# A change to a kernel

A Trainium2 kernel in raw Bass. Each change is traced through the code before it is run; then its result is given, and at the end why.

## The inputs

From the reference program:

~~~python
D_MODEL = 1024
BATCH = 1
SEQ = 128
DEPTH = 2
DEC_BATCH = 1
DEC_SEQ = 256
PAST_LEN = 128
GRID_W = 64
BRANCH_W = 512
N_BRANCH = 4
H_A = 4
DH_A = 128
MLSTM_CHUNK = 128
H_B = 8
DH_B = 64
NA_ROWS = 8
NA_COLS = 16
NA_QCB = 16
NA_KSPAN = 32
H_C = 8
KV_C = 2
DH_C = 64
SWA_WINDOW = 128
SWA_BLK = 128
H_D = 4
DH_D = 64
QBLK = 128
N_GROUPS = 4
EXP_PER_GROUP = 4
N_EXPERTS = N_GROUPS * EXP_PER_GROUP
TOP_K_INNER = 2
D_EXPERT = 256
ROPE_BASE = 10000.0
EPS = 1e-6
IN_SPLITS = (H_A * DH_A, H_A * DH_A, H_A * DH_A, H_A * DH_A, 2 * H_A, 2 * H_A,
             H_B * DH_B, H_B * DH_B, H_B * DH_B,
             H_C * DH_C, KV_C * DH_C, KV_C * DH_C,
             H_D * 2 * DH_D, H_D * 2 * DH_D, H_D * 2 * DH_D,
             N_BRANCH * D_MODEL)
N_IN = sum(IN_SPLITS)
kernel_name = 'hybrid_diffusion_trunk_step'
F32 = jnp.float32
~~~

The reference program's inputs, by name, type and shape:

~~~text
x_prompt: float32 [1, 128, 1024]
x_sample: float32 [1, 256, 1024]
cache_nat_k: float32 [1, 2, 128, 8, 64]
cache_nat_v: float32 [1, 2, 128, 8, 64]
cache_swa_k: float32 [1, 2, 128, 2, 64]
cache_swa_v: float32 [1, 2, 128, 2, 64]
cache_diff_k: float32 [1, 2, 128, 4, 128]
cache_diff_v: float32 [1, 2, 128, 4, 128]
state_mlstm_C: float32 [1, 2, 2, 4, 128, 128]
state_mlstm_n: float32 [1, 2, 2, 4, 128]
state_mlstm_m: float32 [1, 2, 2, 4]
c: float32 [1, 1024]
c_ctx: float32 [1024]
norm_mix: float32 [2, 1024]
norm_ffn: float32 [2, 1024]
norm_final: float32 [1024]
w_mod: float32 [2, 1024, 6144]
b_mod: float32 [2, 6144]
w_in: float32 [2, 1024, 10000]
mlstm_i_bias: float32 [2, 2, 4]
mlstm_f_bias: float32 [2, 2, 4]
mlstm_norm: float32 [2, 512]
nat_rpb: float32 [2, 8, 15, 31]
swa_sink: float32 [2, 8]
diff_lq1: float32 [2, 64]
diff_lk1: float32 [2, 64]
diff_lq2: float32 [2, 64]
diff_lk2: float32 [2, 64]
diff_subln: float32 [2, 128]
w_branch: float32 [2, 4, 512, 1024]
w_out: float32 [2, 1024, 1024]
router_group: float32 [2, 1024, 4]
router_expert: float32 [2, 1024, 16]
w_exp_gate: float32 [2, 16, 1024, 256]
w_exp_up: float32 [2, 16, 1024, 256]
w_exp_down: float32 [2, 16, 256, 1024]
~~~

## The kernel

This version passes the check below. Parts that the changes do not touch are left out, as marked.

~~~python
from contextlib import ExitStack
import numpy as np
import concourse.bass as bass
from concourse import mybir
F32 = mybir.dt.float32
F32R = mybir.dt.float32r
ALU = mybir.AluOpType
ACT = mybir.ActivationFunctionType
AX = mybir.AxisListType.X
P = 128
D = 1024
DEPTH = 2
T_LAT, T_CTX, PAST = 256, 128, 128
TILES = (T_LAT + T_CTX) // P
# ... lines 15 to 20 left out
KD = D // P
EPS = 1e-6
NEG = -1e30
CHUNKS = [("proj", s, 512, 4) for s in ("Aq", "Ak", "Av", "Ao", "Cq")]
# ... lines 25 to 30 left out
CHUNK_NO = {c[1] if c[0] == "proj" else c[:2]: i for i, c in enumerate(CHUNKS)}
GEMM = []
for _c, (_kind, _arg, _w, _nu) in enumerate(CHUNKS):
    GEMM += [(_c, _i, _nu) for _i in range(_nu)]
NG = len(GEMM)
FIRST_UNIT = {}
# ... lines 37 to 39 left out
LAST_UNIT = {c: FIRST_UNIT[c] + CHUNKS[c][3] - 1 for c in FIRST_UNIT}
GRP = 4
NT = GRP + (TILES * P - GRP) // P
OVER = NT - GRP
UNITS = [(_e, _u) for _e in (0, 1) for _u in range(4)] + [(0, 4), (0, 5)]
# ... lines 45 to 50 left out
UT = len(UNITS)
NMOD = 6 * KD
MQ = 4
# ... lines 54 to 57 left out
AU = [(ty, t, j) for ty in "BCD" for t in range(TILES) for j in range(4)]
ROPE = [("C", "q", 0), ("C", "q", 1), ("C", "k", 0), ("C", "k", 2), ("C", "k", 1),
        ("D", "q", 0), ("D", "q", 1), ("D", "k", 0), ("D", "k", 1)]
# ... lines 61 to 66 stand in the diff
        after[g] += steps
    put(0, ("dma", "stateC"))
# ... lines 69 to 100 left out
    for at, r in zip(ROPE_AFTER, ROPE):
# ... lines 102 to 125 left out
    for c in range(4):
        put(FIRST_UNIT[CHUNK_NO["branch", (3, 1)]], ("mt", c))
# ... lines 128 to 136 stand in the diff
    branch3 = steps.index(("gemm", FIRST_UNIT[CHUNK_NO["branch", (3, 0)]]))
    assert d_done < NG
# ... lines 139 to 145 stand in the diff
assert set(TP_NO) == set(TP)
STREAM = [s for s in SCHEDULE if s[0] in ("mod", "gemm")]
NU = len(STREAM) + GRP * UT
RAW = 6
# ... lines 150 to 158 stand in the diff
_o = 0
# ... lines 160 to 163 left out
class Signal:
    def __init__(self, handle, name, per_layer, unit=1, credit=0):
        self.handle, self.name, self.per_layer, self.unit, self.credit, self.n = handle, name, per_layer, unit, credit, 0
    def of(self, instruction):
        instruction.then_inc(self.handle, self.unit)
        self.n += 1
    def at(self, layer, index):
        return self.handle, self.value(layer, index)
# ... lines 172 to 178 stand in the diff
        def sb(name, shape, dt=F32):
            return ctx.enter_context(nc.sbuf_tensor(name, shape, dt))
        signals = {}
        def sg(name, unit=1, credit=0):
            h = ctx.enter_context(nc.semaphore(name))
            signals[name] = Signal(h, name, counts.get(name, 1000), unit, credit)
            return signals[name]
        raw = sb("raw", [P, RAW, 1024])
# ... lines 187 to 190 left out
        bhi0_at = (nc.sbuf_base + 31) // 32 * 32
# ... lines 192 to 200 left out
        qT = sb("qT", [P, 4, TILES * P])
        kT_at = (nc.sbuf_base + 31) // 32 * 32
        kT = sb("kT", [P, 4, TILES * P + PAST])
        ehi = nc.alloc_sbuf_tensor_at("ehi", [P, 2, TILES * P], F32R, offset=kT_at)
# ... lines 205 to 210 stand in the diff
        vc = sb("vc", [P, 512])
# ... lines 212 to 220 left out
        pcol = sb("pcol", [P, PCOLS])
        prow = sb("prow", [P, PROWS])
# ... lines 223 to 228 stand in the diff
        tri = sb("tri", [P, 2, P])
# ... lines 230 to 257 left out
        mrow = kdup[:, 0].rearrange("p a b n -> p (a b n)")
# ... lines 259 to 267 left out
        gact = sig[:, :, :].rearrange("p t n -> p (t n)")[:, TILES * DEXP:].rearrange("p (t n) -> p t n", t=TILES)
# ... lines 269 to 274 stand in the diff
        G = ctx.enter_context(nc.psum_tensor("G", [P, 3, 512], F32))
        S = ctx.enter_context(nc.psum_tensor("S", [P, 2, 512], F32))
        T = ctx.enter_context(nc.psum_tensor("T", [P, 2, 512], F32))
        O = ctx.enter_context(nc.psum_tensor("O", [P, 512], F32))
        w_in = [sg(f"w_in{i}", 16) for i in range(RAW)]
        w_more = [sg(f"w_more{i}", 16) for i in range(RING - RAW)]
# ... lines 281 to 284 left out
        ev_act = sg("ev_act")
# ... lines 286 to 291 stand in the diff
        hf_dve, hh_act, hl_dve = sg("hf_dve"), sg("hh_act"), sg("hl_dve")
# ... lines 293 to 299 stand in the diff
        mc_act, ct_dve, m_out = sg("mc_act"), sg("ct_dve"), sg("m_out", 16)
        ct_in = sg("ct_in", 16)
# ... lines 302 to 308 stand in the diff
        to_pe, th_act, tl_dve = sg("to_pe"), sg("th_act"), sg("tl_dve")
        lam_dve, lam_act = sg("lam_dve"), sg("lam_act")
        gt_pe, gr_act, g_out, g_in = sg("gt_pe"), sg("gr_act"), sg("g_out", 16), sg("g_in", 16)
        mt_pe, mh_act, ml_dve = sg("mt_pe"), sg("mh_act"), sg("ml_dve")
# ... lines 313 to 324 left out
        layer_end = sg("layer_end", credit=1)
# ... lines 326 to 338 left out
        def unit_done(g):
            c, i, n = GEMM[g]
            if i == n - 1:
                return tile_pe, TILES * c + TILES - 1
            return unit_pe, g - c
        def evacuated(c, t):
            if CHUNKS[c][0] in ("proj", "gate"):
                return ev_act, TILES * sum(CHUNKS[i][0] in ("proj", "gate") for i in range(c)) + t
            return ev_dve, TILES * sum(CHUNKS[i][0] not in ("proj", "gate") for i in range(c)) + t
# ... lines 348 to 358 left out
        def load_bias(act, l, b):
# ... lines 360 to 363 left out
            else:
                for m in range(2):
# ... lines 366 to 372 stand in the diff
            gl, el = rt[:, :, 0:4], rt[:, :, 4:20]
# ... lines 374 to 386 left out
            two, size, tiles, base, first, diff, slot = (rw[:, 1, 60:64], rw[:, 0, 60:64], rw[:, 0, 64:68], rw[:, 0, 68:72],
# ... lines 388 to 393 left out
            for t in range(TILES):
                ins = V.tensor_scalar(sel[:, t, :], order[:, 4 + NT:4 + NT + P], cum[:, t, 0:1], gsel[:, t, 0:1],
                                      ALU.is_equal, ALU.mult)
            sel_dve.of(ins)
            prod = rw[:, :, 32:48].rearrange("p t (g e) -> p t g e", g=4)
            for t in range(TILES):
                own(tt(prod[:, t], el[:, t].rearrange("p (g e) -> p g e", g=4),
                       gsel[:, t].unsqueeze(2).to_broadcast([P, 4, 4]), ALU.mult))
# ... lines 402 to 414 left out
            own(tt(sel2, sel2, b4(rw[:, :, 4:5]), ALU.mult))
# ... lines 416 to 421 stand in the diff
            own(V.tensor_scalar(tiles, tiles, 128.0, None, ALU.mult))
# ... lines 423 to 445 left out
        def _(sp):
            rows = a["tokens"]
            for dst, src in ((ident[:, :], a["ident"]), (tri[:, :, :], a["tri"]), (cmask[:, :, :], a["cmask"]),
# ... lines 449 to 454 stand in the diff
                gs = [None if s[0] == "mod" else s[1] for s in STREAM]
                def released(p):
# ... lines 457 to 463 stand in the diff
                    w_in[p % RAW].of(sp.dma_start(raw[:, p % RAW, :], a["units"][bass.ds(l * NU + p, 1), :, :]
# ... lines 465 to 467 left out
                for p in range(RAW):
                    released(p - RAW)
# ... lines 470 to 487 stand in the diff
                    elif s == ("experts",):
                        def expert_load(n, block):
                            r = n % RING
                            w = w_more[r] if r < RAW else w_in[r - RAW]
                            w.of(sp.dma_start(
                                expert_raw(n), a["units"][bass.ds(block + (l * NU + len(STREAM) + n % RAW), 1), :, :]
# ... lines 494 to 510 stand in the diff
                        def next_block(i, k, block):
                            for n in range(k * RAW, (k + 1) * RAW):
                                sp.wait_ge(*e_lo.in_tile(l, i, UT, n))
# ... lines 514 to 529 left out
            sp.wait_ge(layer_end.handle, DEPTH + 1)
            sp.dma_start(yacc[:, 0, :], a["norm_final"].partition_broadcast(P)).then_inc(fin_gain_in, 16)
            for t in range(TILES):
                sp.wait_ge(fin_y_dve, t + 1)
                sp.dma_start(out["tokens"][t], xn[:, t, :]).then_inc(fin_out, 16)
            sp.wait_ge(fin_out, 16 * TILES)
            for s, n in ((kv_out["B"], 2), (kv_out["C"], 2), (kv_out["D"], 2), (m_out, 6), (x_saved, 1), (g_out, 2)):
                sp.wait_ge(s.handle, 16 * n * DEPTH)
        @block.gpsimd
        def _(pool):
# ... lines 540 to 544 left out
            pool.memset(dummy[:, 0:1], 0.0).then_inc(lo_done.handle, RAW)
            pool.memset(dummy[:, 9:10], 0.0).then_inc(e_unit.handle, RAW)
            pool.memset(dummy[:, 10:11], 0.0).then_inc(e_lo.handle, RAW)
# ... lines 548 to 554 stand in the diff
                chain = [0]
                def need(s, i):
                    pool.wait_ge(s.handle, s.value(l, i))
                def own(ins):
                    pool_ord.of(ins)
                    chain[0] += 1
                    pool.wait_ge(*pool_ord.at(l, chain[0] - 1))
                def carry(c=0):
                    nc.gpsimd.tensor_tensor(dummy[:, c:c + 1], ones[:, 0:1], ones[:, 0:1], ALU.mult)
                def split(g):
                    pool.wait_ge(*hi_done.at(l, g))
                    k = g % CONV
                    lo_done.of(nc.gpsimd.tensor_tensor(wlo[:, k, :], raw[:, POS_OF[g] % RAW, :], whi[:, k, :].bitcast(F32),
                                                       ALU.subtract))
# ... lines 569 to 571 left out
                    return nc.gpsimd.tensor_tensor(dst, dst, cval[:, 0, 0:width], ALU.pow)
# ... lines 573 to 586 stand in the diff
# ... lines 587 to 643 left out
                    elif s == ("experts",):
# ... lines 645 to 647 left out
                        def rows_out(i):
# ... lines 649 to 651 left out
                            pool.wait_ge(y_out.handle, y_out.value(l, 0) + i * 16)
                            yo_free.of(nc.gpsimd.tensor_tensor(dummy[:, 12:13], ones[:, 0:1], ones[:, 0:1], ALU.mult))
                        def rows_in(i):
# ... lines 655 to 660 stand in the diff
# ... lines 661 to 676 left out
            nc.gpsimd.tensor_scalar(st[:, 0:3], st[:, 0:3], 1.0 / D, EPS, ALU.mult, ALU.add).then_inc(fin_rstd_pool, 1)
# ... lines 678 to 680 left out
        def _(act):
# ... lines 682 to 687 stand in the diff
                    act.wait_ge(s.handle, s.value(l, i))
                def own(ins):
                    act_ord.of(ins)
                    chain[0] += 1
                    act.wait_ge(*act_ord.at(l, chain[0] - 1))
                def split(g):
                    p = POS_OF[g]
                    w = w_in[p % RAW]
                    act.wait_ge(w.handle, w.value(l, p // RAW))
                    if g >= CONV:
                        need(*unit_done(g - CONV))
# ... lines 699 to 705 stand in the diff
                def rows_high(hf, i):
                    act.wait_ge(*q_t.in_tile(l, i, 2, hf))
# ... lines 708 to 714 left out
                def small_out(i, w):
                    act.wait_ge(*sp_pe.at(l, i))
                    sp_act.of(nc.scalar.activation(prob[0:w, 0, 0, :], O[0:w, 0:384], ACT.Copy))
                for s in SCHEDULE:
# ... lines 719 to 724 stand in the diff
                        for t in range(TILES):
                            if w == 1:
# ... lines 727 to 735 stand in the diff
                                                            .rearrange("p (t n) -> p t n", t=TILES), ACT.Copy))
# ... lines 737 to 745 left out
                    elif s[0] == "gemm":
# ... lines 747 to 751 left out
                        if i == n - 1 and kind in ("proj", "gate"):
                            for t in range(TILES):
# ... lines 754 to 764 left out
                                else:
# ... lines 766 to 768 left out
                                    if t == 0 and arg == "Bq":
                                        act.wait_ge(*rope_dve.at(l, 4))
# ... lines 771 to 811 left out
                    elif s == ("prepare",):
                        act.wait_ge(*par_in.at(l, 2))
                        smh_act.of(nc.scalar.activation(smhi[:, :, :], small[:, :, :], ACT.Copy))
                        act.wait_ge(*lam_dve.at(l, 0))
# ... lines 816 to 824 stand in the diff
# ... lines 825 to 829 left out
                    elif s[0] == "tp":
                        ty, w, j = s[1:]
                        i = TP_NO[ty, w, j]
                        act.wait_ge(*tp_pe.at(l, i))
# ... lines 834 to 890 left out
                    elif s[0] == "pv":
# ... lines 892 to 896 left out
                        else:
                            n = TYPES.index(ty)
                            if u == 12:
                                need(kv_out["B"], 1)
                                act.wait_ge(*rope_dve.at(l, 8))
# ... lines 902 to 904 left out
                    elif s == ("hn", 0):
                        act.wait_ge(*mh_dve.at(l, MU.index((1, 2))))
# ... lines 907 to 921 left out
                    elif s[0] == "mt":
                        c = s[1]
                        act.wait_ge(*mt_pe.at(l, c))
# ... lines 925 to 933 stand in the diff
                        rows_high(1, 0)
                    elif s == ("experts",):
                        def one_tile(i, last):
                            def tanh(e):
                                act.wait_ge(*e_unit.in_tile(l, i, UT, GATED[e]))
# ... lines 939 to 955 left out
                            act.wait_ge(*e_unit.in_tile(l, i, UT, UT - 1))
# ... lines 957 to 962 left out
            act.wait_ge(layer_end.handle, DEPTH + 1)
# ... lines 964 to 967 left out
        def _(pe):
            pe.wait_ge(const_in, 16 * NCONST)
# ... lines 970 to 975 stand in the diff
                    if i > passed.get(s.name, -1):
                        passed[s.name] = i
                        pe.wait_ge(s.handle, s.value(l, i))
                read = {b: None for b in ("S0", "S1", "T0", "T1", "O")}
                def free(*banks):
                    last = {}
                    for b in banks:
                        if read[b] is not None:
                            sgl, i = read[b]
                            last[sgl.name] = (sgl, max(i, last.get(sgl.name, (sgl, i))[1]))
                    for sgl, i in last.values():
                        need(sgl, i)
                def three(dst, st_hi, st_lo, mv_hi, mv_lo, start, stop):
# ... lines 989 to 998 stand in the diff
                        if j % MQ == 0:
                            free("O")
# ... lines 1001 to 1003 left out
                        for k in range(KD):
                            for q in range(MQ):
                                mm = nc.tensor.matmul(O[32 * q:32 * q + 32, c0:c0 + P], cond[:, k, :],
                                                      raw[:, MODPOS[j - MQ + 1 + q] % RAW, k * P:(k + 1) * P],
                                                      start=(k == 0), stop=(k == KD - 1))
# ... lines 1009 to 1022 stand in the diff
                            need(hf_dve, KD + c)
                            free(f"S{c % 2}")
                            for t in range(TILES):
                                mm = nc.tensor.transpose(S[:, c % 2, t * P:(t + 1) * P],
# ... lines 1027 to 1032 stand in the diff
                            free(f"T{c % 2}")
# ... lines 1034 to 1038 left out
                            if w and c:
# ... lines 1040 to 1045 stand in the diff
                        kind, arg, width, _ = CHUNKS[c]
# ... lines 1047 to 1071 left out
                    elif s == ("mgate",) or s == ("route",):
# ... lines 1073 to 1085 left out
                        if w == 16:
                            mg_pe.of(mm)
# ... lines 1088 to 1098 stand in the diff
                        for t in range(TILES):
# ... lines 1100 to 1251 left out
                    elif s[0] == "to":
# ... lines 1253 to 1255 left out
                        for t in range(TILES):
                            mm = nc.tensor.transpose(T[:, j % 2, t * P:(t + 1) * P],
                                                     slot["AD"[i] + "q"][:, t, j * P:(j + 1) * P], ident[:, :])
# ... lines 1259 to 1265 stand in the diff
                        read["T1"] = (gr_act, s[1])
# ... lines 1267 to 1276 left out
                    elif s == ("experts",):
                        def gate_up(i, e, u):
                            n = UNITS.index((e, u))
                            pe.wait_ge(*e_lo.in_tile(l, i, UT, n))
# ... lines 1281 to 1286 left out
                        def down(i, e, f):
                            n = UNITS.index((e, 4 + f))
                            pe.wait_ge(*e_lo.in_tile(l, i, UT, n))
# ... lines 1290 to 1303 left out
                        def turn(i):
                            pe.wait_ge(hs_in.handle, hs_in.value(l, 0) + (i - 1) * 16)
# ... lines 1306 to 1310 left out
                        def one_tile(i, last):
                            pe.wait_ge(*q_lo.in_tile(l, i, 2, 1))
                            for n, (e, u) in enumerate(UNITS):
# ... lines 1314 to 1323 left out
                                if n in TURN_HID:
# ... lines 1325 to 1331 stand in the diff
                        for hf in range(2):
                            for c in range(4):
                                for t in range(TILES):
                                    mm = nc.tensor.matmul((T[:, 1, :], G[:, 2, :])[hf][:, c * P:(c + 1) * P],
                                                          hn[:, t, (4 * hf + c) * P:(4 * hf + c + 1) * P], sel[:, t, :],
                                                          start=(t == 0), stop=(t == TILES - 1))
                            q_t.of(mm)
                        need(gates_dve, 0)
                        for t in range(TILES):
                            mm = nc.tensor.matmul(O[:, 0:GRP], sel[:, t, :], hn[:, t, D:ROW],
                                                  start=(t == 0), stop=(t == TILES - 1))
# ... lines 1343 to 1347 left out
        def _(dve):
# ... lines 1349 to 1353 left out
            nc.vector.tensor_scalar(cond[:, :, :], cond_t, 0.5, None, ALU.mult).then_inc(cond_dve, 1)
            nc.vector.memset(dummy[:, 2:3], 0.0).then_inc(layer_end.handle, 1)
            nc.vector.memset(dummy[:, 4:5], 0.0).then_inc(e_hid.handle, 2)
# ... lines 1357 to 1362 stand in the diff
                    dve.wait_ge(s.handle, s.value(l, i))
                def own(*instructions):
                    for ins in instructions:
                        dve_ord.of(ins)
                        chain[0] += 1
                    dve.wait_ge(*dve_ord.at(l, chain[0] - 1))
                V = nc.vector
                def tt(o, i0, i1, op):
                    return V.tensor_tensor(o, i0, i1, op)
                def heads(ap):
# ... lines 1373 to 1378 stand in the diff
                def rows_low(hf, i):
                    dve.wait_ge(*q_hi.in_tile(l, i, 2, hf))
                    c4 = slice(4 * hf, 4 * hf + 4)
                    q_lo.of(tt(hlo[:, c4, 0:P], (T[:, 1, :], G[:, 2, :])[hf].rearrange("p (c n) -> p c n", c=4),
                               hhi[:, c4, 0:P].bitcast(F32), ALU.subtract))
                for s in SCHEDULE:
                    if s == ("prepare",):
# ... lines 1386 to 1392 left out
                        own(tt(lam[:, 5:6], lam[:, 4:5], row("lam", 0, 1), ALU.subtract))
# ... lines 1394 to 1413 stand in the diff
                        def low(c):
# ... lines 1415 to 1431 left out
                    elif s[0] == "gemm":
# ... lines 1433 to 1446 left out
                        if i == n - 1 and kind == "wout":
                            dve.wait_ge(*g_in.at(l, 1))
                            for t in range(TILES):
                                dve.wait_ge(*tile_pe.at(l, TILES * c + t))
                                if arg == 0:
                                    dve.wait_ge(*x_in.at(l, 0))
                                    dve.wait_ge(*ev_pool.at(l, pooled(CHUNK_NO["branch", (3, 1)], t)))
# ... lines 1454 to 1651 left out
# ... lines 1652 to 1658 stand in the diff
# ... lines 1659 to 1727 left out
def _stream(i):
    units = np.empty((DEPTH, NU, P, 1024), np.float32)
    o = {}
    at = 0
# ... lines 1732 to 1769 left out
def _layout(i):
# ... lines 1771 to 1774 left out
    pcol = np.concatenate([cols(i["norm_mix"]), cols(i["norm_ffn"]), cols(i["b_mod"]),
# ... lines 1776 to 1797 left out
    cond = np.zeros((P, KD, 32), np.float32)
# ... lines 1799 to 1831 left out
~~~

## The check

Each version is built for the chip and then run in the instruction-level simulator with its race detector on. The run must end, and the outputs must be finite and agree with the reference within bounds. A version can fail by a data race, a semaphore race, a deadlock, NaN or inf, wrong values, a read of memory that it has not written, or a refusal by the build. The simulator fills memory that was never written with NaN and refuses most reads of bytes that still belong to an earlier tile. The race detector takes semaphore waits and drains, with what follows from them, as order. Queue order serves between TensorE's matmuls and transposes, except in the row-tile case below; on another engine it does not order a compute instruction's write after an earlier compute instruction's read, whatever the distance. It also counts as data races, when nothing orders them, two engines on one PSUM bank and 32-partition quadrant, reads included; two matmuls from different row tiles of one tiling mode into one bank and quadrant; and two Pool instructions in which different Q7 cores both read or both write the same 16 partitions, the cores being counted from each operand's start partition. A wait on an engine's compute instruction covers its earlier compute instructions. Most reads of SBUF or PSUM bytes last written under another tensor's name are refused, padding included.

## Change 1, to the kernel above

~~~diff
--- before.py
+++ after.py
@@ -61,6 +61,8 @@
 ROPE_AFTER = (20, 21, 22, 22, 23, 43, 45, 47, 49)
 BIASED = [u for u, (ty, t, j) in enumerate(AU) if ty in "BC" and t < 2]
 SMALL = 36
+NEXT = 2 * KD
+assert DEPTH == 2
 def schedule():
     after = {g: [] for g in range(-1, NG)}
     def put(g, *steps):
@@ -128,9 +130,7 @@
     for c in range(4, 8):
         put(FIRST_UNIT[CHUNK_NO["wout", 0]] + 1, ("mt", c))
     put(max(d_done, LAST_UNIT[CHUNK_NO["gate", (3, 0)]]), ("dma", "loadX"))
-    steps = [("mod", j) for j in range(4)] + [("dma", "params")] + [("mod", j) for j in range(4, 8)]
-    steps += [("modv", 0), ("modt", 0)]
-    steps += [("mod", j) for j in range(8, 16)] + [("modv", 1), ("modt", 1), ("dma", "saveX"), ("norm", 0), ("prepare",)]
+    steps = [("dma", "params"), ("dma", "saveX"), ("norm", 0), ("prepare",)]
     for g in range(NG):
         steps.append(("gemm", g))
         steps += after[g]
@@ -139,7 +139,7 @@
     late = [s for s in steps[branch3:] if s in [("to", 1, i) for i in range(4)] or s in (("hn", 1), ("hr", 1)) or
             (s[0] in ("sc", "sn", "pt", "pv") and s[1] >= 24)]
     steps = steps[:branch3] + late + [s for s in steps[branch3:] if s not in late]
-    steps += [("norm", 1), ("route",), ("experts",), ("end",)]
+    steps += [("norm", 1)] + [("mod", j) for j in range(NEXT)] + [("route",), ("experts",), ("end",)]
     return steps
 SCHEDULE = schedule()
 TP_NO = {s[1:]: i for i, s in enumerate(s for s in SCHEDULE if s[0] == "tp")}
@@ -150,9 +150,11 @@
 RING = 2 * RAW
 CONV = 3
 NBLOCK = OVER * UT // RAW
-assert UT % RING == 0 and len(STREAM) % RAW == 0 and NG % CONV == 0 and UT % CONV == 0
+assert UT % RING == 0 and NG % CONV == 0 and UT % CONV == 0
 POS_OF = [p for p, s in enumerate(STREAM) if s[0] == "gemm"]
-MODPOS = [p for p, s in enumerate(STREAM) if s[0] == "mod"]
+MODPOS = {s[1]: p for p, s in enumerate(STREAM) if s[0] == "mod"}
+RINGN = len(STREAM) - NEXT
+assert all(MODPOS[j] == RINGN + j for j in range(NEXT))
 PC_NMIX, PC_NFFN, PC_BMOD, PC_N = 0, KD, 2 * KD, 2 * KD + NMOD
 PCOLS = PC_N + 2 * H_A
 ROWS = {}
@@ -172,7 +174,7 @@
     def in_tile(self, layer, tile, per_tile, index):
         return self.handle, (layer * NT + tile) * per_tile + (index + 1 + self.credit)
     def value(self, layer, index):
-        return (layer * self.per_layer + (index + 1 + self.credit)) * self.unit
+        return layer * (self.per_layer * self.unit) + (index + 1 + self.credit) * self.unit
 def program(nc, a, out, counts):
     ctx = ExitStack()
     with ctx:
@@ -205,6 +207,7 @@
         elo = nc.alloc_sbuf_tensor_at("elo", [P, 2, TILES * P], F32R, offset=kT_at + 4 * 2 * TILES * P)
         hn = nc.alloc_sbuf_tensor_at("hn", [P, TILES, ROW], F32, offset=bhi0_at)
         hs = nc.alloc_sbuf_tensor_at("hs", [P, ROW], F32, offset=bhi0_at + 4 * (TILES + 1) * D)
+        spare = nc.alloc_sbuf_tensor_at("spare", [P, 2, D], F32, offset=bhi0_at + 4 * (TILES + 1) * D)
         yo = nc.alloc_sbuf_tensor_at("yo", [P, D], F32, offset=pB_at)
         h_sorted = nc.dram_tensor("h_sorted", (NT * P, ROW), F32, kind="Internal").ap()
         y_sorted = nc.dram_tensor("y_sorted", (NT * P, D), F32, kind="Internal").ap()
@@ -223,6 +226,7 @@
         cT = sb("cT", [P, 2 * H_A, DH_A])
         modc = sb("modc", [P, 6, KD, 2])
         acol = sb("acol", [P, KD, 2])
+        modn = sb("modn", [P, NEXT, 2])
         cond = sb("cond", [P, KD, 32])
         grow = sb("grow", [16, P])
         ident = sb("ident", [P, P])
@@ -269,6 +273,11 @@
         more = [yacc[:, t, :] for t in range(TILES)]
         more += [pB[:, :, :, :].rearrange("p a t n -> p (a t n)")[:, (1 + i) * D:(2 + i) * D] for i in range(TILES)]
         assert len(more) == RING - RAW
+        kTf, qTf = kT[:, :, :].rearrange("p j n -> p (j n)"), qT[:, :, :].rearrange("p j n -> p (j n)")
+        home = [kTf[:, 0:D], kTf[:, D:2 * D], qTf[:, 0:D], spare[:, 0, :], spare[:, 1, :]]
+        home += [raw[:, r, :] for r in (2, 3, 4, 5, 0, 1)]
+        home += home[0:5]
+        assert len(home) == NEXT
         def row(name, lo=0, hi=None):
             s, e = ROWS[name]
             return prow[:, s + lo:(s + hi if hi is not None else e)]
@@ -286,6 +295,9 @@
         ev_dve = sg("ev_dve")
         ev_pool = sg("ev_pool")
         mod_pe, mod_act, modt_pe, mod_dve = sg("mod_pe"), sg("mod_act"), sg("modt_pe"), sg("mod_dve")
+        nx_in = [sg(f"nx_in{q}", 16, credit=MQ) for q in range(NEXT // MQ)]
+        nx_pe, nx_act, nxt_pe, nx_dve = (sg("nx_pe", credit=NEXT), sg("nx_act", credit=2), sg("nxt_pe", credit=2),
+                                         sg("nx_dve", credit=1))
         par_in, x_saved, x_in = sg("par_in", 16), sg("x_saved", 16), sg("x_in", 16)
         sq_act, rstd_pool, xn_dve, nt_pe = sg("sq_act"), sg("rstd_pool"), sg("xn_dve"), sg("nt_pe")
         xn_act, hl_pool = sg("xn_act"), sg("hl_pool")
@@ -293,7 +305,7 @@
         smh_act, sml_dve = sg("smh_act"), sg("sml_dve")
         mg_pe, mg_dve, ln_act, lf_dve = sg("mg_pe"), sg("mg_dve"), sg("ln_act"), sg("lf_dve")
         mb_pe, cc_dve = sg("mb_pe"), sg("cc_dve")
-        tp_pe, tp_act, rope_dve = sg("tp_pe"), sg("tp_act"), sg("rope_dve")
+        tp_pe, tp_act, rope_dve = sg("tp_pe"), sg("tp_act", 2), sg("rope_dve")
         diag_pool, m1_pe, mmax_dve, mexp_act, ms_dve = (sg("diag_pool"), sg("m1_pe"), sg("mmax_dve"), sg("mexp_act"),
                                                         sg("ms_dve"))
         kw_pool, m2_pe, sT_act, m3_pe, mh_dve = sg("kw_pool"), sg("m2_pe"), sg("sT_act"), sg("m3_pe"), sg("mh_dve")
@@ -302,7 +314,7 @@
         bz_pool = sg("bz_pool")
         keys_in, vals_in, bias_in = sg("keys_in", 16), sg("vals_in", 16), sg("bias_in", 16)
         kv_out = {ty: sg(f"kv_out{ty}", 16) for ty in "BCD"}
-        sc_pe, sa_dve, nm_dve, ex_act, pn_dve = sg("sc_pe"), sg("sa_dve"), sg("nm_dve"), sg("ex_act"), sg("pn_dve")
+        sc_pe, sa_dve, nm_dve, ex_act, pn_dve = sg("sc_pe"), sg("sa_dve", 3), sg("nm_dve"), sg("ex_act"), sg("pn_dve")
         pt_pe, pa_act, pb_dve, pv_pe = sg("pt_pe"), sg("pa_act"), sg("pb_dve"), sg("pv_pe")
         oh_act, ol_dve, yd_act = sg("oh_act"), sg("ol_dve"), sg("yd_act")
         hs_dve, hr_pool, tanh_act, hn_dve = sg("hs_dve"), sg("hr_pool"), sg("tanh_act"), sg("hn_dve")
@@ -366,7 +378,7 @@
                     bias_in.of(act.dma_start(bias[:, m, 0:T_LAT], a["swa_mask"][t]))
         def bias_index(b):
             return b if b < 8 else (9 if b < 12 else 11)
-        def route(dve, need, own, tt, rows_low):
+        def route(dve, need, own, tt, rows_low, next_mods):
             V = nc.vector
             need(rt_pe, 0)
             own(V.tensor_copy(rt[:, :, :], O[:, 0:60].rearrange("p (t n) -> p t n", t=TILES)))
@@ -416,6 +428,7 @@
             own(tt(sel1, sel1, sel2, ALU.add))
             gates_dve.of(tt(hn[:, :, D:ROW], sel1, b4(rw[:, :, 15:16]), ALU.mult))
             rows_low(1)
+            next_mods()
             at = order[:, 4:4 + GRP]
             own(V.tensor_scalar(tiles, size, 128.5, None, ALU.is_gt))
             own(V.scalar_tensor_tensor(tiles, size, 256.5, tiles, ALU.is_gt, ALU.add))
@@ -449,6 +462,13 @@
                              (rope_t[:, :, :], a["rope"]), (cond[:, :, :], a["cond"]),
                              (order[:, :], a["order"]), (x[:, 0, :], rows[0]), (x[:, 1, :], rows[1]), (x[:, 2, :], rows[2])):
                 sp.dma_start(dst, src).then_inc(const_in, 16)
+            def next_mod(j, layer):
+                return sp.dma_start(home[j], a["units"][layer * NU + RINGN + j])
+            for j in range(NEXT):
+                if j in (11, 15):
+                    sp.wait_ge(nx_pe.handle, MQ if j == 11 else 2 * MQ)
+                next_mod(j, 0).then_inc(nx_in[j // MQ].handle, 16)
+            sp.wait_ge(nx_pe.handle, 3 * MQ)
             with sp.Fori(0, DEPTH) as l:
                 def need(s, i):
                     sp.wait_ge(s.handle, s.value(l, i))
@@ -457,7 +477,7 @@
                     if p < 0:
                         sp.wait_ge(*e_lo.in_tile(l, 0, UT, p))
                     elif gs[p] is None:
-                        sp.wait_ge(*mod_pe.at(l, STREAM[p][1]))
+                        sp.wait_ge(*mod_pe.at(l, STREAM[p][1] - NEXT))
                     else:
                         sp.wait_ge(*lo_done.at(l, gs[p]))
                 def load(p):
@@ -470,18 +490,18 @@
                     load(p)
                 p = 0
                 for s in SCHEDULE:
-                    if s[0] in ("mod", "gemm"):
-                        if p + RAW < len(STREAM):
+                    if s[0] in ("mod", "gemm") and p < RINGN:
+                        if p + RAW < RINGN:
                             released(p)
                             load(p + RAW)
                         p += 1
                     elif s == ("dma", "params"):
-                        sp.wait_ge(*layer_end.at(l, -1))
                         par_in.of(sp.dma_start(pcol[:, :], layer_of("pcol").rearrange("a p n -> p (a n)")))
                         par_in.of(sp.dma_start(prow[:, :], layer_of("prow").rearrange("a n -> (a n)").partition_broadcast(P)))
                         par_in.of(sp.dma_start(small[:, :, :], layer_of("small").rearrange("a p k n -> p (a k) n")))
                         sp.wait_ge(const_in, 16 * NCONST)
                     elif s == ("dma", "saveX"):
+                        sp.wait_ge(*layer_end.at(l, -1))
                         x_saved.of(sp.dma_start(a["x_scratch"].rearrange("t p n -> p t n"), x))
                     elif s == ("dma", "stateC"):
                         ct_in.of(sp.dma_start(cT[:, :, :], layer_of("state_C").rearrange("a p h n -> p (a h) n")))
@@ -494,17 +514,32 @@
                                 .rearrange("a p n -> p (a n)")))
                         def block_at(b):
                             return sp.value_load(gidx[0:1, b:b + 1], min_val=0, max_val=GRP * UT - RAW)
+                        def next_layer(j):
+                            nx_in[j // MQ].of(next_mod(j, DEPTH - 1))
+                        need(sc_pe, len(AU) - 1)
+                        for j in range(3):
+                            next_layer(j)
+                        need(*unit_done(LAST_UNIT[CHUNK_NO["branch", (3, 1)]]))
+                        for j in range(3, 5):
+                            next_layer(j)
+                        need(mt_pe, 3)
                         need(kv_out["D"], 1)
-                        sp.wait_ge(*tp_pe.at(l, TP_NO["D", "k", 3]))
-                        sp.wait_ge(*mt_pe.at(l, 3))
                         for n in range(TILES):
                             expert_load(n, 0)
-                        for r in range(RAW):
-                            released(len(STREAM) - RAW + r)
-                            expert_load(RAW + r, RAW)
+                        for j in range(5, 11):
+                            released(max(p for p in range(RINGN) if p % RAW == (2, 3, 4, 5, 0, 1)[j - 5]))
+                            next_layer(j)
+                        need(nx_pe, MQ - 1)
+                        for j in range(11, 15):
+                            next_layer(j)
                         need(nt_pe, 2 * KD - 1)
                         for n in range(TILES, RAW):
                             expert_load(n, 0)
+                        need(nx_pe, 2 * MQ - 1)
+                        next_layer(15)
+                        need(nx_pe, 3 * MQ - 1)
+                        for r in range(RAW):
+                            expert_load(RAW + r, RAW)
                         need(*evacuated(CHUNK_NO["wout", 1], TILES - 1))
                         sp.wait_ge(*g_out.at(l, 1))
                         load_gate(sp, 1)
@@ -548,7 +583,7 @@
             pool.memset(dummy[:, 11:12], 0.0).then_inc(yo_free.handle, 1)
             pool.memset(zeros, 0.0).then_inc(zero_pool, 1)
             pool.wait_ge(zero_pool, 1)
-            pool.wait_ge(mod_pe.handle, 12)
+            pool.wait_ge(nx_pe.handle, NEXT)
             for i in range(NT):
                 pool.dma_start(h_sorted[i * P:(i + 1) * P, :], zeros).then_inc(zero_out, 16)
             with pool.Fori(0, DEPTH) as l:
@@ -573,14 +608,14 @@
                 first = True
                 for s in SCHEDULE:
                     if s[0] == "norm":
+                        if s[1] == 0:
+                            split(0)
+                            split(1)
                         pool.wait_ge(*sq_act.at(l, 3 * s[1] + 2))
                         if first:
                             pool.wait_ge(start_dve, 6)
                             first = False
                         rstd_pool.of(rstd(st[:, 0:3], st[:, 0:3], D, 3, None))
-                        if s[1] == 0:
-                            split(0)
-                            split(1)
                         for c in range(1, KD, 2):
                             pool.wait_ge(*hf_dve.at(l, KD * s[1] + c))
                             pool.wait_ge(*hh_act.at(l, KD * s[1] + c))
@@ -655,6 +690,7 @@
                             carry(13)
                             hs_in.of(nc.gpsimd.dma_start(hs[:, :], h_sorted[bass.ds(i * P, P), :]))
                         pool.wait_ge(*h_out.at(l, TILES - 1))
+                        pool.wait_ge(*nx_pe.at(l, NEXT - 1))
                         rows_in(1)
                         with pool.Fori(0, NT - 2) as i:
                             pool.wait_ge(*e_hid.in_tile(l, i, GRP, GRP - 1))
@@ -682,6 +718,11 @@
             act.wait_ge(const_in, 16 * NCONST)
             nc.scalar.activation(cond_t, cond[:, :, :], ACT.Tanh, scale=0.5).then_inc(cond_act, 1)
             nc.scalar.activation(dummy[:, 1:2], ident[:, 0:1], ACT.Copy).then_inc(hi_done.handle, RAW)
+            for h in range(2):
+                act.wait_ge(nx_pe.handle, (h + 1) * KD)
+                if h:
+                    act.wait_ge(nxt_pe.handle, h)
+                nc.scalar.activation(mrow, G[:, h, 0:2 * P], ACT.Copy).then_inc(nx_act.handle, 1)
             with act.Fori(0, DEPTH) as l:
                 chain = [0]
                 def need(s, i):
@@ -699,7 +740,7 @@
                     hi_done.of(nc.scalar.activation(whi[:, g % CONV, :], raw[:, p % RAW, :], ACT.Copy))
                 def high(i, n):
                     r = n % RING
-                    w, first = (w_more[r], 0) if r < RAW else (w_in[r - RAW], len(STREAM) // RAW)
+                    w, first = (w_more[r], 0) if r < RAW else (w_in[r - RAW], len(range(r - RAW, RINGN, RAW)))
                     act.wait_ge(w.handle, w.value(l, first + n // RING) + i * (16 * (UT // RING)))
                     act.wait_ge(*e_unit.in_tile(l, i, UT, n - CONV))
                     hi_done.of(nc.scalar.activation(whi[:, n % CONV, :], expert_raw(n), ACT.Copy))
@@ -719,6 +760,8 @@
                     if s[0] == "norm":
                         w = s[1]
                         if w == 0:
+                            split(0)
+                            split(1)
                             act.wait_ge(layer_end.handle, layer_end.value(l, -1))
                         else:
                             need(kv_out["B"], 1)
@@ -727,9 +770,6 @@
                                 act.wait_ge(*ev_pool.at(l, pooled(CHUNK_NO["wout", 1], t)))
                             sq_act.of(nc.scalar.activation(xn[:, t, :], x[:, t, :], ACT.Square,
                                                            accum_out=st[:, t:t + 1]))
-                        if w == 0:
-                            split(0)
-                            split(1)
                         def back(c):
                             act.wait_ge(*nb_pe.at(l, c))
                             nb_act.of(nc.scalar.activation(hn[:, :, c * P:(c + 1) * P], S[:, c % 2, 0:384]
@@ -816,9 +856,9 @@
                         lam_act.of(nc.scalar.activation(lam[:, 2:4], lam[:, 0:2], ACT.Exp))
                     elif s[0] == "modv":
                         g = s[1]
-                        act.wait_ge(*mod_pe.at(l, KD * g + KD - 1))
-                        if g:
-                            act.wait_ge(*modt_pe.at(l, g - 1))
+                        act.wait_ge(*mod_pe.at(l, KD * g + KD - 1 - NEXT))
+                        if g > 2:
+                            act.wait_ge(*modt_pe.at(l, g - 3))
                         if g == 2:
                             act.wait_ge(*tp_pe.at(l, TP_NO["C", "k", 1]))
                         mod_act.of(nc.scalar.activation(mrow, O[:, 256:512], ACT.Copy))
@@ -925,9 +965,16 @@
                         mh_act.of(nc.scalar.activation(hhi[:, c, :], T[:, c % 2, 0:384], ACT.Copy, scale=0.5))
                     elif s == ("route",):
                         need(*unit_done(NG - 1))
+                        def next_rows(h):
+                            act.wait_ge(*nx_pe.at(l, KD * h + KD - 1))
+                            if h:
+                                act.wait_ge(*nxt_pe.at(l, 0))
+                            nx_act.of(nc.scalar.activation(mrow, G[:, h, 0:2 * P], ACT.Copy))
                         for n in range(3):
                             high(0, n)
+                        next_rows(0)
                         small_out(1, 20)
+                        next_rows(1)
                         rows_high(0, 0)
                         act.wait_ge(*rt_dve.at(l, 0))
                         rt_act.of(nc.scalar.activation(rw[:, :, 0:5], rw[:, :, 8:13], ACT.Exp))
@@ -970,6 +1017,25 @@
             nc.tensor.transpose(T[:, 0, 0:P], ident[:, :], ident[:, :]).then_inc(unit_pe.handle, CONV)
             pe.wait_ge(start_dve, 1)
             pe.wait_ge(cond_dve, 2)
+            def next_quad(q, signal):
+                for k in range(KD):
+                    for i in range(MQ):
+                        mm = nc.tensor.matmul(G[32 * i:32 * i + 32, q // 2, P * (q % 2):P * (q % 2 + 1)], cond[:, k, :],
+                                              home[MQ * q + i][:, k * P:(k + 1) * P], start=(k == 0), stop=(k == KD - 1))
+                        if k == KD - 1:
+                            signal(mm)
+            def next_turned(h):
+                for b in range(2):
+                    mm = nc.tensor.transpose(T[:, 0, (2 * h + b) * P:(2 * h + b + 1) * P], mrow[:, b * P:(b + 1) * P],
+                                             ident[:, :])
+                return mm
+            for q in range(NEXT // MQ):
+                pe.wait_ge(nx_in[q].handle, 16 * MQ)
+                next_quad(q, lambda mm: mm.then_inc(nx_pe.handle, 1))
+                if q % 2:
+                    pe.wait_ge(nx_act.handle, q // 2 + 1)
+                    next_turned(q // 2).then_inc(nxt_pe.handle, 1)
+            pe.wait_ge(nx_dve.handle, 1)
             with pe.Fori(0, DEPTH) as l:
                 passed = {}
                 def need(s, i):
@@ -989,10 +1055,21 @@
                     nc.tensor.matmul(dst, st_hi, mv_hi, start=start, stop=False)
                     nc.tensor.matmul(dst, st_hi, mv_lo, start=False, stop=False)
                     return nc.tensor.matmul(dst, st_lo, mv_hi, start=False, stop=stop)
+                def quad(q):
+                    need(nx_in[q], MQ - 1)
+                    next_quad(q, nx_pe.of)
+                def turned(h):
+                    need(nx_act, h)
+                    if h == 0:
+                        free("T0")
+                    nxt_pe.of(next_turned(h))
+                    read["T0"] = None
                 pe.wait_ge(*yo_act.in_tile(l, 0, 1, -1))
                 for s in SCHEDULE:
                     if s[0] == "mod":
                         j = s[1]
+                        if j < NEXT:
+                            continue
                         p = MODPOS[j]
                         w = w_in[p % RAW]
                         pe.wait_ge(w.handle, w.value(l, p // RAW))
@@ -1009,14 +1086,14 @@
                                 if k == KD - 1:
                                     mod_pe.of(mm)
                     elif s[0] == "modv":
-                        read["O"] = (mod_act, s[1])
+                        read["O"] = (mod_act, s[1] - 2)
                     elif s[0] == "modt":
-                        need(mod_act, s[1])
+                        need(mod_act, s[1] - 2)
                         free("T1")
                         for b in range(2):
                             mm = nc.tensor.transpose(T[:, 1, b * P:(b + 1) * P], mrow[:, b * P:(b + 1) * P], ident[:, :])
                         modt_pe.of(mm)
-                        read["T1"] = (mod_dve, s[1])
+                        read["T1"] = (mod_dve, s[1] - 2)
                     elif s[0] == "norm":
                         w = s[1]
                         def back(c):
@@ -1027,6 +1104,9 @@
                                                          probT[:, c % 2, 0, t * P:(t + 1) * P], ident[:, :])
                             nb_pe.of(mm)
                             read[f"S{c % 2}"] = (nb_act, c)
+                        if w:
+                            need(*evacuated(CHUNK_NO["wout", 1], 0))
+                            quad(0)
                         need(xn_dve, 2 * w + 1)
                         need(xn_act, w)
                         for c in range(KD):
@@ -1040,6 +1120,7 @@
                                 back(c - 1)
                         if w:
                             back(KD - 1)
+                            quad(1)
                     elif s[0] == "gemm":
                         g = s[1]
                         c, i, n = GEMM[g]
@@ -1088,11 +1169,16 @@
                             read["O"] = (mg_dve, 0)
                         else:
                             rt_pe.of(mm)
+                            need(*evacuated(CHUNK_NO["wout", 1], 1))
+                            quad(2)
                             need(rg_dve, 0)
                             for o, m in ((128, tri[:, 0, :]), (140, ones[:, :])):
                                 mm = nc.tensor.matmul(O[:, o:o + 12].rearrange("p (t n) -> p t n", t=TILES), m,
                                                       rw[:, :, 16:20], start=True, stop=True)
                             rc_pe.of(mm)
+                            turned(0)
+                            quad(3)
+                            turned(1)
                     elif s == ("mcum",):
                         need(lf_dve, 0)
                         free("O")
@@ -1259,7 +1345,7 @@
                         to_pe.of(mm)
                         read[f"T{j % 2}"] = (tl_dve, 4 * i + j)
                     elif s[0] == "gt":
-                        need(mod_dve, 2 if s[1] == 0 else 5)
+                        need(mod_dve, 3 * s[1])
                         free("T1")
                         gt_pe.of(nc.tensor.transpose(T[0:16, 1, 0:P], modc[:, 2 + 3 * s[1], :, :]
                                                      .rearrange("p j c -> p (j c)"), ident[:, :]))
@@ -1325,7 +1411,7 @@
                                     turn_hid(i, TURN_HID.index(n))
                                 if n == TURN_NEXT and not last:
                                     turn(i + 1)
-                        free("T0", "T1", "S0", "S1", "O")
+                        free("T1", "S0", "S1", "O")
                         need(*evacuated(CHUNK_NO["wout", 1], 2))
                         need(nb_act, KD - 1)
                         need(sel_dve, 0)
@@ -1357,6 +1443,11 @@
             nc.vector.memset(dummy[:, 5:6], 0.0).then_inc(e_hl.handle, 1)
             nc.vector.memset(dummy[:, 6:7], 0.0).then_inc(yo_act.handle, 1)
             dve.wait_ge(start_dve, 8)
+            def next_cols():
+                return nc.vector.tensor_copy(modn[:, :, :],
+                                             T[:, 0, :].rearrange("p (j c) -> p j c", c=32)[:, :, 0:2])
+            dve.wait_ge(nxt_pe.handle, 2)
+            next_cols().then_inc(nx_dve.handle, 1)
             with dve.Fori(0, DEPTH) as l:
                 chain = [0]
                 def need(s, i):
@@ -1373,6 +1464,12 @@
                     return ap.rearrange("p (h n) -> p h n", h=4)
                 def wide(col4):
                     return col4.unsqueeze(2).to_broadcast([P, 4, P])
+                def gains(g, o):
+                    own(V.tensor_scalar(acol[:, :, :], modc[:, g, :, :], 1.0, None, ALU.add))
+                    own(tt(acol[:, :, :], acol[:, :, :], pcol[:, o:o + KD].unsqueeze(2).to_broadcast([P, KD, 2]), ALU.mult))
+                def next_mods():
+                    need(nxt_pe, 1)
+                    nx_dve.of(next_cols())
                 def unit_low(i, n):
                     dve.wait_ge(hi_done.handle, hi_done.value(l, NG + n) + i * UT)
                     e_lo.of(tt(wlo[:, n % CONV, :], expert_raw(n), whi[:, n % CONV, :].bitcast(F32), ALU.subtract))
@@ -1394,20 +1491,21 @@
                         own(V.tensor_copy(mst[:, 0:8], row("m0")))
                     elif s[0] == "modt":
                         g = s[1]
-                        if g == 0:
-                            dve.wait_ge(*par_in.at(l, 2))
-                        dve.wait_ge(*modt_pe.at(l, g))
+                        dve.wait_ge(*modt_pe.at(l, g - 2))
                         b = pcol[:, PC_BMOD + KD * g:PC_BMOD + KD * (g + 1)]
                         mod_dve.of(tt(modc[:, g, :, :], T[:, 1, 0:256].rearrange("p (j c) -> p j c", c=32)[:, :, 0:2],
                                       b.unsqueeze(2).to_broadcast([P, KD, 2]), ALU.add))
-                        if g in (1, 4):
-                            dve.wait_ge(*mod_dve.at(l, g))
-                            o = PC_NMIX if g == 1 else PC_NFFN
-                            own(V.tensor_scalar(acol[:, :, :], modc[:, g, :, :], 1.0, None, ALU.add))
-                            own(tt(acol[:, :, :], acol[:, :, :],
-                                   pcol[:, o:o + KD].unsqueeze(2).to_broadcast([P, KD, 2]), ALU.mult))
+                        if g == 4:
+                            dve.wait_ge(*mod_dve.at(l, g - 2))
+                            gains(g, PC_NFFN)
                     elif s[0] == "norm":
                         w = s[1]
+                        if w == 0:
+                            dve.wait_ge(*par_in.at(l, 2))
+                            dve.wait_ge(*nx_dve.at(l, -1))
+                            own(tt(modc[:, 0:2, :, :].rearrange("p g j c -> p (g j) c"), modn[:, :, :],
+                                   pcol[:, PC_BMOD:PC_BMOD + NEXT].unsqueeze(2).to_broadcast([P, NEXT, 2]), ALU.add))
+                            gains(1, PC_NMIX)
                         dve.wait_ge(*rstd_pool.at(l, w))
                         for t in (0, 2):
                             xn_dve.of(V.tensor_scalar(xn[:, t, :], x[:, t, :], st[:, t:t + 1], None, ALU.mult))
@@ -1652,7 +1750,7 @@
                     elif s == ("route",):
                         for n in range(3):
                             unit_low(0, n)
-                        route(dve, need, own, tt, lambda hf: rows_low(hf, 0))
+                        route(dve, need, own, tt, lambda hf: rows_low(hf, 0), next_mods)
                     elif s == ("experts",):
                         def one_tile(i, last):
                             def hidden(e):
~~~

### Trace

1. Hunks in order.
- Constants: `NEXT = 16`.
- `schedule`: mods 0..15 and `modv`/`modt` 0, 1 leave the head; `("mod", 0..15)` follow `("norm", 1)`.
- `MODPOS` becomes a dict; `RINGN = len(STREAM) - 16`; the `% RAW` assert is dropped.
- `Signal.value` is regrouped.
- New buffers: `spare` at the offset of `hs`; `modn` [128,16,2]; `home[0..15]` over `kT`, `qT`, `spare`, `raw`.
- New signals `nx_in0..3`, `nx_pe`, `nx_act`, `nxt_pe`, `nx_dve`; `tp_act` gets unit 2, `sa_dve` unit 3.
- `route` calls `next_mods`.
- SP: 16 prologue loads; `params` loses the `layer_end` wait, `saveX` gains it; loads into `home` in the experts step.
- Pool: zeroing waits on `nx_pe`; the splits move up; a wait before `rows_in(1)`.
- ACT: prologue copies G0/G1 to `mrow`; `high` index; splits; `modv` indices; `next_rows`.
- PE: `next_quad` into G0/G1, `next_turned` into T0; indices minus 2; `T0` leaves the experts `free`.
- DVE: `next_cols` into `modn`; `gains`; `modc` groups 0, 1.

2. Counts. `value` is the same product regrouped. The units 2 and 3 pass through `of` and `value` alike on the printed uses; compute increments above 1 already occur (`then_inc(lo_done.handle, RAW)`). The prologue gives each `nx_in` 4×16 = 64, `nx_pe` 16, `nx_act` 2, `nxt_pe` 2 and `nx_dve` 1, equal to the credits. `need(nx_in[q], 3)` is 128 in layer 0 and 192 in layer 1, the full count of four DMAs. `mod_pe` counts mods 16..47, so `modv` 2 waits on index 7 and `modv` 5 on index 31. `mod_dve` holds four per layer: `gt` 0 and 1 wait on indices 0 and 3, groups 2 and 5. All agree.

3. Ring. The `home` list pairs `raw` slots (2,3,4,5,0,1) with j = 5..10, and `released` takes the last position of each slot below `RINGN`. `len(range(r - RAW, RINGN, RAW))` is the number of stream loads into that slot. That matches `w_in`.

4. Prologue. `home[11..14]` repeat `home[0..3]`, read by quad 0; the wait is `nx_pe >= 4`. `home[15]` repeats `home[4]`, read by quad 1; the wait is 8. The `raw` homes belong to quads 1 and 2, and `sp.wait_ge(nx_pe.handle, 3 * MQ)` precedes the stream loads. ACT reads G0 after `nx_pe >= 8`, and PE waits for `nx_act >= 1` before quad 2, which writes G1. The second `mrow` write waits on `nxt_pe >= 1`. `pe.wait_ge(nx_dve.handle, 1)` holds T0 until DVE has read it. No cycle and no overlap appear here.

5. `params` without `layer_end`, layer 1. The DMAs overwrite `pcol`, `prow` and `small`. SP has passed the experts step of layer 0, with `need(nt_pe, 2 * KD - 1)` and waits on `e_lo`, a DVE signal raised after `route`. That covers DVE's reads. PE's use in `route` of `smhi` and `smlo`, the split copies of `small`, precedes `rt_pe`, which DVE awaits. Reads inside the experts step are left out. This closes on the printed lines.

6. In-loop loads into `kT` and `qT`: `need(sc_pe, len(AU) - 1)` precedes j = 0..2. It covers PE's score reads and, through them, the writers. `ehi`/`elo` alias `kT`, but they are written in the experts step, after `e_lo`/`e_unit`, later in PE order than quad 3. The read of `home[0]` is under the name `kT`, freshly written by the DMA under that name.

7. `spare`. It lies 16 KiB past `bhi0_at`, for 8 KiB. `hn` spans 3×ROW×4 bytes; `hn[:, t, D:ROW]` feeds `O[:, 0:GRP]`, so ROW is 1028 and `hn` takes 12336 bytes, below 16384. The branch operands there are read by PE until `unit_done(LAST_UNIT[branch (3,1)])`, awaited before j = 3, 4. `hs` shares the bytes, and `pool.wait_ge(*nx_pe.at(l, NEXT - 1))` precedes `rows_in(1)`. For layer 1 the loads come a full layer after the last `hs` use. The alias is ordered on both sides.

8. In-loop G banks. The GEMM tiles t = 0..2 appear to sit in G0..G2; those lines are left out. `quad(0)` writes G0 after `evacuated(wout1, 0)`. `quad(2)` writes G1 after `evacuated(wout1, 1)`. ACT reads G0 after `nx_pe` index 7, while PE writes G1, another bank. ACT reads G1 after index 15. Does quad 1's `start=True` harm quad 0's columns in the same bank? The Trainium skill, PSUM — Partial Sum Buffer, states that `first_mm` clears bits, not data, and quad 0's groups are finished. Each i uses its own quadrant. The four outputs are column tiles, as in the old `O` form.

9. Who overwrites G0/G1 afterwards? `gate_up` and `down` are left out. They follow `turned(1)` in PE order, and `turned(1)` runs `need(nx_act, 1)`, which covers both ACT reads.

10. T0. `turned(0)` runs `free("T0")`, covering the last `norm` 1 reader. It writes columns 0:256, `turned(1)` columns 256:512, and DVE reads the bank after `need(nxt_pe, 1)`. Then `read["T0"] = None`, and `T0` has left the experts `free`. Does PE write T0 in the experts step before `next_cols` completes? The printed writes go to `T[:, 1, :]`, `G[:, 2, :]` and `O`. `one_tile` begins with `q_lo.in_tile(l, i, 2, 1)`. In `route`, `rows_low(1)` stands before `next_mods()`, so that signal does not cover `next_cols`. `e_lo` for n ≥ 3 is raised by DVE in the experts step, after `route`, and `gate_up` waits on it per unit. Units 0..2 are not covered. The targets of `gate_up`, `turn` and `turn_hid` are left out. `turn_hid` needs hidden values, later than unit 3. The point stays open for units 0..2 only.

11. Cycle search in `route`. PE order: `rt_pe`, quad 2, `rg_dve`, `rc_pe`, `turned(0)`, quad 3, `turned(1)`, `q_t`. ACT order: `high(0, 0..2)`, `next_rows(0)`, `small_out`, `next_rows(1)`, `rows_high(0)`. `high(0, 0..2)` uses `w_more0..2`, loaded before the j = 5 loads. `next_rows(1)` needs quad 3, which needs `nx_in3`; j = 15 waits on `nx_pe` 7 and `nt_pe` 15, both raised before `route`. `quad(0)` needs only j = 0..3. `quad(1)` needs j = 4, which waits on `unit_done(LAST_UNIT[branch (3,1)])`, and j = 5..7, released by the last GEMM splits. `small_out(1, 20)` waits on `sp_pe` 1, and the `route` result `rt_pe` may depend on it; `next_rows(0)` ahead of it needs only quad 1. DVE's `next_mods` needs `turned(1)`, which needs no later DVE work. No cycle.

12. `mrow` in `next_rows(0)`. The previous reader is `modt` 5 on PE, earlier than quad 1, so `nx_pe` index 7 covers it. The previous writer is ACT's `modv` 5, which that transpose awaited.

13. `modn` and `acol`. `nx_dve.at(l, -1)` is 1 in layer 0 and 2 in layer 1. The next `next_cols` follows the `own` wait on the `modn` read. The rewrite of `modc` and `acol` at `norm` 0 sits behind `par_in`, hence behind SP's experts waits. Layer 0's tail loads layer `DEPTH - 1` = 1, and layer 1's repeat is unused.

14. Moved splits. ACT's `split(0)` now precedes `layer_end`. It writes `whi[:, 0]`, last read by PE's final expert units. The printed `split` waits only on `w_in` for g < 3. That load follows `released(p - RAW)`, an `e_lo` wait on DVE, which covers PE's units three places earlier only. Between them ACT's `one_tile` holds `e_unit.in_tile(l, i, UT, UT - 1)`, which covers the last unit's reads. Pool's `wlo` write waits on `hi_done` and inherits that order.

15. Space grows by 128 bytes for `modn`, and eight semaphores are added.

16. No printed line yields a certain fault. The riskiest new access is DVE's `next_cols` read of T0 against later PE writes; the `e_lo` waits close it from unit 3 on, and the earlier targets are left out. The forecast is a pass.

Verdict before the run: it passes the check (chance of passing: 62 in 100).

### Result

The version passed the check. It also gave the right result on a Trainium2 chip.

## Why change 1 passed

A near version failed with a data race:

~~~text
PsumBankConflict: PSUM bank conflict (core 0): PE WRITE(T) and the earlier DVE READ(T) both use PSUM bank 5, partitions 0-31, and nothing orders them: the earlier instruction is DVE instruction #7 and engine PE is only synchronized with DVE instructions through #2.
Prior Instruction I-10728 : DVE TensorCopy wait:S[nxt_pe]>=1 out=[dt.float32@modn_set:[[32, 128], [1, 16]]] in=[dt.float32@T_set:[[1024, 128], [32, 8], [1, 2]]]  update:S[nx_dve]++1
[cut]
~~~

From that version to this one (the hunks that bear on the fault; 7 others are left out):

~~~diff
--- before.py
+++ after.py
@@ -1037,5 +1036,5 @@
                     pe.wait_ge(nx_act.handle, q // 2 + 1)
                     next_turned(q // 2).then_inc(nxt_pe.handle, 1)
-            pe.wait_ge(nx_dve.handle, 2)
+            pe.wait_ge(nx_dve.handle, 1)
             with pe.Fori(0, DEPTH) as l:
                 passed = {}
@@ -1443,10 +1444,9 @@
             nc.vector.memset(dummy[:, 6:7], 0.0).then_inc(yo_act.handle, 1)
             dve.wait_ge(start_dve, 8)
-            def next_cols(h):
-                return nc.vector.tensor_copy(modn[:, KD * h:KD * h + KD, :],
-                                             T[:, 0, 2 * P * h:2 * P * (h + 1)].rearrange("p (j c) -> p j c", c=32)[:, :, 0:2])
-            for h in range(2):
-                dve.wait_ge(nxt_pe.handle, h + 1)
-                next_cols(h).then_inc(nx_dve.handle, 1)
+            def next_cols():
+                return nc.vector.tensor_copy(modn[:, :, :],
+                                             T[:, 0, :].rearrange("p (j c) -> p j c", c=32)[:, :, 0:2])
+            dve.wait_ge(nxt_pe.handle, 2)
+            next_cols().then_inc(nx_dve.handle, 1)
             with dve.Fori(0, DEPTH) as l:
                 chain = [0]
~~~

The fragile place is bank `T[:, 0, :]`, which `next_turned` fills in two halves (columns 0:256, then 256:512) for DVE to copy into `modn`. The message's bank 5 is this bank: `G` takes 0-2 and `S` 3-4.

The near version copied one half at a time, behind `dve.wait_ge(nxt_pe.handle, h + 1)`. The message names that first copy: `wait:S[nxt_pe]>=1`, 8 groups of 2 columns. The PE write is cut off. PE is synchronized with DVE only through #2 there, so the write stands before PE's wait on `nx_dve`; the one write of this bank left there is the prologue's second `next_turned`, which waits only on `nx_in` and `nx_act`. PE's one wait on DVE's copies, `pe.wait_ge(nx_dve.handle, 2)`, came after the whole prologue loop.

The two accesses use different columns, but that does not separate them. The message counts two engines on one bank and quadrant as a conflict. The Trainium skill, PSUM — Partial Sum Buffer, agrees: it reports a hardware error on trn2 even for disjoint columns of a bank. The near version on a chip is not run.

The passing version reads the bank once, behind `dve.wait_ge(nxt_pe.handle, 2)`, so both pairs of transposes are complete first. `pe.wait_ge(nx_dve.handle, 1)` then keeps PE's layer loop out of the bank until that copy ends.

The trace in hindsight. Step 10 came nearest: it named T0 and `need(nxt_pe, 1)`, the in-loop wait for both halves. Step 4 cleared the prologue without citing `dve.wait_ge(nxt_pe.handle, 2)`, the line that prevents the near version's conflict; step 16 named only later PE writes as the risk.

Step 5 is false in "`e_lo`, a DVE signal raised after `route`": `unit_low(0, n)` raises it for n = 0..2 before `route`, as step 10 has it.

Steps 5, 6, 8, 9, 12 and 14 rested on left-out lines; step 7 inferred ROW; step 11 guessed at `rt_pe`. The pass settles step 10's open doubt: the detector found no unordered T0 write in expert units 0..2.

To carry over. Where TensorE fills one PSUM bank in parts and another engine copies it out, check that the reader waits for the last part, or that each later write waits for the earlier read; disjoint columns in one bank and quadrant do not separate them. Check a prologue copy of the code as well as the loop.
